# Conditioned transformer block: retention and stick-breaking attention heads, gating, feed-forward network

A Trainium2 kernel in Tile, and a series of changes to it. Each change is traced through the code, then its result is given.

The kernel computes one conditioned transformer block on 512 positions of width 1024, with most fp32 operands split into a high and a low part so that `mm3` builds a product from three matmuls. DMAs load weight pieces from `wp` by their index in `PLAN`, ScalarE and VectorE form the two parts, and TensorE accumulates in eight PSUM banks shared out as four "ps", three "z" and one "av" slot. After four retention heads, the loop `for h in range(17)` runs sixteen attention heads out of phase: `sb_turn` finishes the weights of head `h - 1`, `sb_front` and `sb_scan` start head `h`, and the `sb_out` of head `h - 1` is queued in `due` until a `gemm` reaches `k == 2`. The DRAM tiles `spill`, `gspill` and `vspill` carry results between phases. Recorded reads and writes order the engines, and a tile takes a slot of its tag at its first write, in the order of the code.

## The inputs

The reference program's inputs, by name, type and shape:

~~~text
x: float32 [1, 512, 1024]
c: float32 [1, 1024]
w_ada: float32 [1, 1024, 6144]
b_ada: float32 [1, 6144]
g_norm1: float32 [1, 1024]
w_in: float32 [1, 1024, 11264]
b_branch: float32 [1, 2048]
w_proj_sb: float32 [1, 1024, 1024]
w_proj_ret: float32 [1, 2048, 1024]
w_out: float32 [1, 1024, 1024]
g_norm2: float32 [1, 1024]
w_ffn_in: float32 [1, 1024, 5632]
w_ffn_out: float32 [1, 2816, 1024]
g_final: float32 [1024]
~~~

## The kernel

This version passes the check below. Parts that the changes do not touch are left out, as marked.

~~~python
from contextlib import ExitStack
import numpy as np
import concourse.bacc as _bacc
import concourse.bass as bass
import concourse.tile as tile
from concourse import mybir
from concourse._compat import with_exitstack
from concourse.bass_utils import run_bass_kernel_spmd
F32 = mybir.dt.float32
F32R = mybir.dt.float32r
I32 = mybir.dt.int32
AF = mybir.ActivationFunctionType
ALU = mybir.AluOpType
PSUM = bass.MemoryType.PSUM
DRAM = bass.MemoryType.DRAM
P = 128
D = 1024
S = 512
KT = D // P
SBH = 16
HD = 64
RH = 4
RK = 256
RV = 512
DFF = 2816
NF = DFF // P
EPS = 1e-6
WCOLS = 1024
C_Q, C_K, C_V = 0, 1024, 2048
C_RQ, C_RK, C_RV, C_RG, C_BR = 3072, 4096, 5120, 7168, 9216
PE_SHIFT = (0,)
FF_CHUNKS = ((0, 1), (1, 2), (3, 2), (5, 2), (7, 2), (9, 2))
def weight_plan():
    plan = []
    def add(key, src, r0, nk, cols):
        plan.append((key, src, r0, nk, cols))
    def rng(a, n):
        return [(a, n)]
    for kt in range(KT):
        add(("start", kt), "w_in", kt * P, 1, [(C_RQ, 256), (C_RK, 256), (C_RV, 512)])
    groups = [(("vg", h), (C_RV + h * RV, C_RG + h * RV)) for h in range(1, RH)] + [("sv", (C_V, C_V + 512))]
    for name, cols in groups:
        for half in range(2):
            for c in range(2):
                for piece in range(2):
                    add((name, half, c, piece), "w_in", half * 512 + piece * 256, 2, rng(cols[c], 512))
    for p in range(8):
        add(("sq", p), "w_in", 0, 8, rng(C_Q + p * P, P))
        add(("sk", p), "w_in", 0, 8, rng(C_K + p * P, P))
    for h in range(RH):
        if h:
            for half in range(2):
                for c, at in enumerate((C_RQ, C_RK)):
                    add(("qk", h, half, c), "w_in", half * 512, 4, rng(at + h * RK, RK))
        else:
            for part in range(4):
                add(("rg", 0, part), "w_in", part * 256, 2, rng(C_RG, 512))
        for i in range(4):
            add(("pr", h, i), "w_proj_ret", h * RV, 4, rng(i * 256, 256))
    for i in range(8):
        add(("ps", i), "w_proj_sb", 0, 8, rng(i * P, P))
    for g in range(2):
        for half in range(2):
            for c in range(2):
                add(("gates", g, half, c), "w_in", half * 512, 4, rng(C_BR + g * 512 + c * 256, 256))
    for i in range(8, 16):
        add(("br", i), "w_in", 0, 8, rng(C_BR + i * P, P))
    for i in range(8):
        add(("wo", i), "w_out", 0, 8, rng(i * P, P))
    for p in range(NF // 2):
        for half, c in ((0, 0), (0, 1), (1, 1), (1, 0)):
            add(("ff", p, half, c), "w_ffn_in", half * 512, 4, rng(c * DFF + p * 256, 256))
    for c, (p0, n) in enumerate(FF_CHUNKS):
        for i in range(4):
            add(("fo", c, i), "w_ffn_out", p0 * 256, 2 * n, rng(i * 256, 256))
    return plan
BUFS = dict(raw=3, araw=2, whi=4, wlo=4, h=8, q=8, v=4, s=8, qp=2, o=8, t=7, ps=4, z=3, av=1, sm=12)
PLAN = weight_plan()
WIDX = {e[0]: n for n, e in enumerate(PLAN)}
ADA = (
    [(j, 8 + j) for j in range(8)]
    + [(16 + 2 * i, 17 + 2 * i) for i in range(4)]
    + [(24 + j, 32 + j) for j in range(8)]
    + [(40 + 2 * i, 41 + 2 * i) for i in range(4)]
)
SM_BADA, SM_G1, SM_G2, SM_GF, SM_BB, SM_C, SM_N = 0, 48, 56, 64, 72, 88, 96
GEO = ((0, 0, 0, 512), (1, 0, 128, 384), (2, 0, 256, 256), (2, 256, 384, 128))
SEG = ((0, 1, 384, 896), (1, 2, 0, 0), (2, 1, 0, 512), (3, 0, 0, 0))
TGEO = ((0, 0), (1, 0), (2, 0), (1, 384))
TBANKW = (512, 512, 256)
@with_exitstack
def kernel_body(
    ctx: ExitStack,
# ... lines 94 to 100 left out
):
    nc = tc.nc
    cpool = ctx.enter_context(tc.tile_pool(name="cpool", bufs=1))
    wpool = ctx.enter_context(tc.tile_pool(name="wpool", bufs=1))
    apool = ctx.enter_context(tc.tile_pool(name="apool", bufs=1))
    pspool = ctx.enter_context(tc.tile_pool(name="pspool", bufs=8, space=PSUM))
    dpool = ctx.enter_context(tc.tile_pool(name="dpool", bufs=1, space=DRAM))
    uid = [0]
    def nm(s):
        uid[0] += 1
        return f"{s}_{uid[0]}"
    def ps():
        return pspool.tile([P, S], F32, tag="ps", bufs=BUFS["ps"], name=nm("ps"))
    def psa():
        return pspool.tile([P, S], F32, tag="av", bufs=BUFS["av"], name=nm("av"))
    def psz():
        return pspool.tile([P, S], F32, tag="z", bufs=BUFS["z"], name=nm("z"))
    def pair(tag):
        return apool.tile([P, 2, S], F32R, tag=tag, bufs=BUFS[tag], name=nm(tag))
    def tmp():
        return apool.tile([P, S], F32, tag="t", bufs=BUFS["t"], name=nm("t"))
    def otile():
        return apool.tile([P, S], F32, tag="o", bufs=BUFS["o"], name=nm("o"))
    def small(n, dt=F32):
        return cpool.tile([P, n], dt, tag=f"sm{n}{dt}", bufs=BUFS["sm"], name=nm("sm"))
    def f(ap):
        return ap.bitcast(F32)
    NCON = P + 48
    con = cpool.tile([P, NCON], F32, name="con")
    def table(src):
        t = wpool.tile([P, WCOLS], F32, tag="wlo", bufs=BUFS["wlo"], name=nm("table"))
        nc.sync.dma_start(t[:, : src.shape[1]], src)
        return t
    sm = cpool.tile([P, SM_N], F32, name="sm")
    cact = wpool.tile([P, D], F32, tag="whi", bufs=BUFS["whi"], name="cact")
    nc.sync.dma_start(sm, smalls)
    xpairs = [apool.tile([P, 2 * S], F32, tag="q", bufs=BUFS["q"], name=nm("x")) for _ in range(KT // 2)]
    xts = [xpairs[j // 2][:, j % 2 * S : j % 2 * S + S] for j in range(KT)]
    for j, two in enumerate(xpairs):
        nc.sync.dma_start(two, xT[j * P : (j + 1) * P, :])
    ident = con[:, 0:P]
    gk = con[:, P : P + 16]
    gq = con[:, P + 16 : P + 32]
    gq2 = con[:, P + 32 : P + 48]
    ones = cpool.tile([P, P], F32, name="ones")
    nc.vector.memset(ones, 1.0)
    eps = cpool.tile([P, 1], F32, name="eps")
    nc.vector.memset(eps, EPS)
    shifts = cpool.tile([P, KT], F32, name="shifts")
# ... lines 150 to 152 left out
    mod = cpool.tile([P, 48], F32, name="mod")
    ccol, g1b = mod[:, 0:KT], mod[:, KT : 2 * KT]
    negones = cpool.tile([P, P], F32R, name="negones")
    nc.vector.tensor_scalar_mul(negones, ones, -1.0)
    def load_raw(src, n, tag="raw"):
        raw = wpool.tile([P, WCOLS], F32, tag=tag, bufs=BUFS[tag], name=nm(tag))
        nc.sync.dma_start(raw[:, :n], src[:, :n])
        return raw
    def split(dst_hi, dst_lo, src, scale=1.0, eng=None):
        nc.scalar.activation(dst_hi, src, AF.Copy, scale=scale)
        if isinstance(scale, float) and scale == 1.0:
            return (eng or nc.vector).tensor_sub(dst_lo, src, f(dst_hi))
        return nc.vector.scalar_tensor_tensor(
            dst_lo, src, scale, f(dst_hi), op0=ALU.mult, op1=ALU.subtract
        )
    last_low = [None]
    due = []
    def weight(key, adding=False):
        idx = WIDX[key]
        _, _, _, nk, cols = PLAN[idx]
        nc_cols = sum(n for _, n in cols)
        n = nk * nc_cols
        raw = load_raw(wp[idx], n)
        hi = wpool.tile([P, WCOLS], F32R, tag="whi", bufs=BUFS["whi"], name=nm("whi"))
        lo = wpool.tile([P, WCOLS], F32R, tag="wlo", bufs=BUFS["wlo"], name=nm("wlo"))
        if adding:
            nc.scalar.activation(hi[:, :n], raw[:, :n], AF.Copy)
            low_dma(wp[idx][:, :n], hi[:, :n], lo[:, :n])
        else:
            last_low[0] = split(hi[:, :n], lo[:, :n], raw[:, :n])
        v = lambda t: t[:, :n].rearrange("p (k c) -> p k c", k=nk)
        return v(hi), v(lo)
    def mm(o, lhs, rhs, start, stop):
        return nc.tensor.matmul(o, lhs, rhs, start=start, stop=stop, skip_group_check=True).ins
    def mm3(o, lh, ll, rh, rl, start, stop):
        mm(o, lh, rh, start, False)
        mm(o, lh, rl, False, False)
        mm(o, ll, rh, False, stop)
    def gemm(o, w, acts, start=True, stop=True, t0=0, t1=S, ks=None):
        hi, lo = w
        n = len(acts)
        for k in ks or range(n):
            a = acts[k]
            ah, al = a if isinstance(a, tuple) else (a[:, 0, :], a[:, 1, :])
            mm3(o, hi[:, k, :], lo[:, k, :], ah[:, t0:t1], al[:, t0:t1],
                start and k == 0, stop and k == n - 1)
            if k == 2 and due:
                due.pop()()
    def ada_raw(n, tag):
        raws = []
        for half in range(2):
            raw = (apool if tag == "s" else wpool).tile([P, D], F32, tag=tag, bufs=BUFS[tag], name=nm(tag))
            nc.sync.dma_start(raw, wada[2 * n + half])
            raws.append(raw)
        return raws
    def ada(n, raws):
        pair_cols = []
        for raw, c in zip(raws, ADA[n]):
# ... lines 211 to 213 left out
            )
            nc.vector.tensor_add(mod[:, c : c + 1], col, sm[:, SM_BADA + c : SM_BADA + c + 1])
            pair_cols.append(mod[:, c : c + 1])
        return pair_cols
    def gain(scale, g):
        a = small(1)
        nc.vector.scalar_tensor_tensor(a, scale, 1.0, g, op0=ALU.add, op1=ALU.mult)
        return a
# ... lines 222 to 228 left out
    def colsum(o, sq, first=True, last=True):
        for b in range(4):
            mm(o[:, b : b + 1], sq[:, b * P : (b + 1) * P], ones[:, 0:1],
               first and b == 0, last and b == 3)
# ... lines 233 to 258 left out
    HALVES = (slice(0, 256), slice(256, 512))
# ... lines 260 to 267 left out
    def sigmoid_tables():
        return tc.keep_in_program_order(nc.scalar.preload_act_table_set("sigmoid_and_others"))
    def ln_exp_tables():
        return tc.keep_in_program_order(
            nc.scalar.preload_act_table_set("natural_log_exp_and_others")
        )
    last_diag = [None]
    def bcast(yc, o=None):
        y, cst = yc
        o = o or psz()
        for b in range(4):
            dg = cpool.tile([P, P], F32, tag="diag", bufs=3, name=nm("diag"))
# ... lines 280 to 284 left out
    def rms(o, n):
        v = small(4)
        nc.vector.tensor_scalar(v, o[:, 0:4], 1.0 / n, EPS, op0=ALU.mult, op1=ALU.add)
        return rsqrt_act(v)
# ... lines 289 to 295 left out
    def ada_load(n):
        res = {}
        for half in (1, 0) if n == 0 else (0, 1):
            raw = apool.tile([P, D], F32, tag="s", bufs=BUFS["s"], name=nm("sraw"))
# ... lines 300 to 302 left out
    def start_weight(kt):
        raw = load_raw(wp[WIDX[("start", kt)]], WCOLS)
        hi = wpool.tile([P, WCOLS], F32R, tag="whi", bufs=BUFS["whi"], name=nm("whi"))
        lo = wpool.tile([P, WCOLS], F32R, tag="wlo", bufs=BUFS["wlo"], name=nm("wlo"))
        return raw, hi, lo
    raws, wts = {}, {}
    for kt in range(2):
        raws[kt] = ada_load(kt)
        wts[kt] = start_weight(kt)
    nc.sync.dma_start(con[:, P:], consts[:, P:NCON])
    cols_, mods, ts, hs = {}, {}, {}, []
    def dot(n, half):
        col = small(1)
# ... lines 316 to 320 left out
    def dot_pe(n):
        o = ps()
        for k in range(KT):
            mm(o[:, 0:64], raws[n][0][:, k * P : (k + 1) * P], ccol[:, k : k + 1].to_broadcast([P, 64]),
               k == 0, k == KT - 1)
        cols_[n, 0] = o[:, 0:1]
    def mod_shift(n):
        sh = shifts[:, n : n + 1] if n else small(1)
        b = SM_BADA + n
        nc.scalar.activation(sh, cols_[n, 0], AF.Identity, bias=sm[:, b : b + 1])
        mods[n, 0] = sh
    def mod_gain(n):
        a = small(1)
        nc.scalar.activation(a, cols_[n, 1], AF.Identity, bias=g1b[:, n : n + 1],
                             scale=sm[:, SM_G1 + n : SM_G1 + n + 1])
        mods[n, 1] = a
    def w_hi(n):
        raw, hi, _ = wts[n]
        nc.scalar.activation(hi, raw, AF.Copy)
    def w_lo(n):
        raw, hi, lo = wts[n]
        nc.vector.tensor_sub(lo, raw, f(hi))
    ALL = slice(0, S)
    def h_t(n, hv=ALL):
        if n == len(ts):
            ts[n] = otile()
        nc.vector.scalar_tensor_tensor(ts[n][:, hv], xts[n][:, hv], mods[n, 1], r1[:, hv],
                                       op0=ALU.mult, op1=ALU.mult)
    def h_hi(n, hv=ALL):
        if n == len(hs):
            hs.append(pair("h"))
        nc.scalar.activation(hs[n][:, 0, hv], ts[n][:, hv], AF.Identity, bias=mods[n, 0])
    def h_lo(n):
        nc.vector.scalar_tensor_tensor(
            hs[n][:, 1, :], ts[n], mods[n, 0], f(hs[n][:, 0, :]), op0=ALU.add, op1=ALU.subtract
        )
    with tc.manual_schedule(engines={nc.vector.engine, nc.scalar.engine, nc.tensor.engine}):
        nc.scalar.preload_act_table_set("natural_log_exp_and_others")
        busy = ps()
        def keep_busy(n, busy=busy):
            for _ in range(n):
                mm(busy, negones, negones[:, 0:1].to_broadcast([P, S]), True, True)
        keep_busy(5)
        c = sm[:, SM_C : SM_C + KT]
        nc.scalar.activation(ccol, c, AF.Exp, scale=-1.0)
        nc.vector.tensor_scalar(ccol, ccol, 1.0, None, op0=ALU.add)
# ... lines 367 to 372 left out
        nc.vector.scalar_tensor_tensor(
            g1b, sm[:, SM_BADA + KT : SM_BADA + 2 * KT], 1.0, sm[:, SM_G1 : SM_G1 + KT],
            op0=ALU.add, op1=ALU.mult,
        )
        keep_busy(11)
        sq = {}
        for j in range(KT):
# ... lines 380 to 386 left out
            if j == 1:
                nc.vector.tensor_copy(cact[:, 0:S], cb[0])
            elif j == 6:
                nc.scalar.activation(cact[:, S:], cb[1], AF.Copy)
        s0, s1 = (psz()[:, 0:256] for _ in range(2))
        h0, h1 = HALVES
        def column_sums(o, hv, js):
            for j in js:
                mm(o, ones, sq[j][:, hv], j == 5, j == 7)
# ... lines 396 to 406 left out
        dot(1, 0)
        nc.scalar.activation(ts[0][:, h0], ts[0][:, h0], AF.Identity, bias=mods[0, 0])
        rsqrt_rows(s1, r1[:, h1])
        h_t(0, h1)
        nc.scalar.activation(ts[0][:, h1], ts[0][:, h1], AF.Identity, bias=mods[0, 0])
        hs.append(pair("h"))
        w_hi(1)
        qk_ps = [ps() for _ in range(3)] + [psa()]
        v_ps = [ps()] + [psz() for _ in range(3)]
        def qk_products(w, act, hv, start=False, stop=False, banks=range(4)):
            for i in banks:
                mm(qk_ps[i][:, hv], w[:, i * P : (i + 1) * P], act[:, hv], start, stop)
        def v_products(act, w, blocks, start=False, stop=False):
            for b in blocks:
                mm(v_ps[b], act[:, b * P : (b + 1) * P], w[:, 512:], start, stop)
        for kt in range(KT):
# ... lines 423 to 430 left out
            raw, hi, lo = wts[kt]
            ah, al = hs[kt][:, 0, :], hs[kt][:, 1, :]
            z = kt == KT - 1
            if kt == 0:
                for n, hv in enumerate(HALVES):
                    qk_products(raw, ts[0], hv, n == 0)
                    v_products(ts[0], raw, (2 * n, 2 * n + 1), True)
            elif z:
                for b in range(4):
                    v_products(ah, hi, (b,))
# ... lines 441 to 445 left out
                    qk_products(hi, al, ALL, False, True, banks=(i,))
            else:
                qk_products(hi, ah, ALL)
                qk_products(lo, ah, ALL)
                if nx + 1 in PE_SHIFT:
                    dot_pe(nx + 1)
                v_products(ah, hi, range(4))
                v_products(ah, lo, range(4))
                qk_products(hi, al, ALL, False, z)
                v_products(al, hi, range(4), False, z)
            if kt == 5:
                nc.scalar.activation(hs[0][:, 0, :], ts[0], AF.Copy)
            elif z:
                nc.vector.tensor_sub(hs[0][:, 1, :], ts[0], f(hs[0][:, 0, :]))
            if nx < KT:
                dot(nx, 1)
                mod_shift(nx)
                mod_gain(nx)
                h_t(nx)
                h_hi(nx)
                w_lo(nx)
            if nx + 1 < KT:
                w_hi(nx + 1)
    rope = table(consts[:, NCON : NCON + 2 * S])
    cosT, sinT = rope[:, 0:S], rope[:, S : 2 * S]
    o_sb = [None] * 8
    sbq, sbk, sbv = {}, {}, {}
    def sb_qk_store(p, qp, kp):
        qhl, khl = pair("qp"), pair("qp")
        split(qhl[:, 0, :], qhl[:, 1, :], qp, 0.125)
        split(khl[:, 0, :], khl[:, 1, :], kp)
        kt_ = pair("q")
        for hf in range(2):
            r = slice(hf * HD, hf * HD + HD)
            qt = pair("q")
            nc.sync.dma_start(f(qt[0:HD]), f(qhl[r]))
            nc.sync.dma_start(f(qt[HD:P]), f(qhl[r]))
            nc.sync.dma_start(f(kt_[0:HD, hf, :]), f(khl[r, 0, :]))
            nc.sync.dma_start(f(kt_[HD:P, hf, :]), f(khl[r, 1, :]))
            sbq[2 * p + hf] = qt
            sbk[2 * p + hf] = kt_[:, hf, :]
    def sb_qk(p):
        qp, kp = ps(), ps()
        gemm(qp, weight(("sq", p)), hs)
        gemm(kp, weight(("sk", p)), hs)
        low = last_low[0]
        sb_qk_store(p, qp, kp)
        return low
    def causal(t, c):
        ap = t[:, :, c : c + P]
        nc.gpsimd.affine_select(
            ap, ap, pattern=[[0, 2], [1, P]], compare_op=ALU.is_ge, fill=0.0, base=0, channel_multiplier=-1
        )
    def sticks():
        sets = []
        for _ in range(2):
            big, rest = [raw_quarter("s") for _ in range(2)], tmp()
            for t in big:
                nc.gpsimd.memset(t[:, 511:1024:512], 0.0)
                nc.gpsimd.memset(t[:, 895:896], 0.0)
            nc.gpsimd.memset(rest[:, 255:512:256], 0.0)
            sets.append((big[0], rest[:, 0:256], big[1], rest[:, 256:512]))
        return sets
    def sb_front(h):
        q, k = sbq[h], sbk[h]
        z = [psz(), psz(), psz()]
        for i, bank, c, _ in reversed(SEG):
            w = (i + 1) * P
            for n in range(2):
                head_pe[h] = mm(z[bank][:, c : c + w], q[:, n, i * P : (i + 1) * P], k[:, 0:w],
                                n == 0 and c == 0, n == 1)
        n4, n1, b4, b1 = stick_sets[h % 2]
        for segs in ((3,), (2, 0), (1,)):
            for (t4, t1), scale in (((n4, n1), -1.0), ((b4, b1), 1.0)):
                for i, bank, c, at in (SEG[i] for i in segs):
# ... lines 521 to 529 left out
    def sb_turn(n4, n1, b4, b1):
        at = [ps(), ps(), psa()]
        for i, _, _, a in reversed(SEG):
            t = b1 if i == 1 else b4
# ... lines 534 to 538 left out
        for bank in (1,0,2):
            w = TBANKW[bank]
            avs[bank] = hl = pair("s")
            ins = split(hl[:, 0, :w], hl[:, 1, :w], at[bank][:, :w])
        return avs, ins
    def sb_out(h, avs):
# ... lines 545 to 555 left out
        own, oth = (slice(0, HD), slice(HD, P)) if hf == 0 else (slice(HD, P), slice(0, HD))
        nc.sync.dma_start(u2[own], u[oth])
        late_sums.append((o_sb[h // 2], own, u, u2))
    late_sums = []
    def sb_sums():
        while late_sums:
            dst, own, u, u2 = late_sums.pop()
            nc.vector.tensor_add(dst[own], u[own], u2[own])
    head_pe = {}
    def rotary(p1, p2):
        res = []
        for c1, c2, op in ((cosT, sinT, ALU.subtract), (sinT, cosT, ALU.add)):
# ... lines 568 to 570 left out
            nc.vector.tensor_tensor(m1, m1, m2, op=op)
            hl = pair("q")
            split(hl[:, 0, :], hl[:, 1, :], m1)
            res.append(hl)
        return res
    def tok_proj_wide(banks, ws):
        for part, key in enumerate(ws):
            hi, lo = weight(key)
            for k in range(2):
                h = hs[2 * part + k]
                a, z = part == 0 and k == 0, part == 3 and k == 1
                for b in range(4):
# ... lines 583 to 586 left out
    def ret_v(banks):
        vt = [pair("v") for _ in range(4)]
        for t, o in zip(vt, banks):
            split(t[:, 0, :], t[:, 1, :], o)
        return vt
    def ret_scores(h, qk):
        q1, q2, k1, k2 = qk
        z = [psz(), psz(), psz()]
        st = {}
        for j in (3, 2, 1, 0):
            bank, c, t0, w = GEO[j]
            js = slice(j * P, (j + 1) * P)
            for n, (q, k) in enumerate(((q1, k1), (q2, k2))):
                mm3(z[bank][:, c : c + w], k[:, 0, js], k[:, 1, js], q[:, 0, t0:S], q[:, 1, t0:S],
                    n == 0 and j != 2, n == 1)
        for j in (3, 2, 1, 0):
            bank, c, t0, w = GEO[j]
            if bank not in st:
                st[bank] = pair("s")
            hl = st[bank]
            split(hl[:, 0, c : c + w], hl[:, 1, c : c + w], z[bank][:, c : c + w],
                  gk[:, h * 4 + j : h * 4 + j + 1])
        for bank, c, _, _ in reversed(GEO):
            causal(st[bank], c)
        return st
# ... lines 612 to 618 left out
    def ret_out(h, st, vt):
        banks = [psz(), psz(), psz(), psa()]
        ssq = small(4)
        for b, o in enumerate(banks):
            for j in range(b + 1):
                bank, c, t0, _ = GEO[j]
                at = c + b * P - t0
                x, y = (st[bank][:, i, at : at + P] for i in range(2))
                mm(o, x, vt[j][:, 0, :], j == 0, False)
                mm(o, x, vt[j][:, 1, :], False, False)
                mm(o, y, vt[j][:, 0, :], False, j == b)
            nc.scalar.activation(tmp(), o, AF.Square, accum_out=ssq[:, b : b + 1])
        return banks, ret_scale(h, ssq)
    def ret_silu(h):
        banks = [ps() for _ in range(4)]
        tok_proj_wide(banks, [("rg", h, part) for part in range(4)])
        sgs = []
# ... lines 636 to 640 left out
    def ret_gate(h, banks, y, sgs, between=lambda: None):
        for b, (o, sg) in enumerate(zip(banks, sgs)):
            nc.vector.scalar_tensor_tensor(sg, o, y[:, b : b + 1], sg, op0=ALU.mult, op1=ALU.mult)
        ys = []
        for e, o in enumerate((psz(), psz(), psz(), psa())):
            for b, sg in enumerate(sgs):
                nc.tensor.transpose(o[:, b * P : (b + 1) * P], sg[:, e * P : (e + 1) * P], ident)
            hl = pair("s")
            ins = split(hl[:, 0, :], hl[:, 1, :], o)
            ys.append(hl)
            between()
        return ys
    spill = dpool.tile([8, P, S], F32, name="spill")
    gspill = dpool.tile([8, P, S], F32, name="gspill")
    vspill = dpool.tile([8, P, 2, S], F32, name="vspill")
    def ret_proj(h, ys, before=lambda i: None):
        for i in range(4):
            before(i)
            hi, lo = weight(("pr", h, i))
            for c in range(2):
                o = ps()
                gemm(o, (hi[:, :, c * P : (c + 1) * P], lo[:, :, c * P : (c + 1) * P]), ys)
                t = otile()
                nc.scalar.activation(t, o, AF.Copy)
# ... lines 665 to 668 left out
    def gate(i):
        o = ps()
        gemm(o, weight(("br", i), True), hs)
        two = wpool.tile([P, WCOLS], F32, tag="araw", bufs=BUFS["araw"], name=nm("g"))
        g = two[:, :S]
        nc.scalar.activation(g, o, AF.Sigmoid, bias=sm[:, SM_BB + i : SM_BB + i + 1])
        return g, two[:, S:]
    def ret_mix(d):
        g, r = gate(8 + d)
        nc.sync.dma_start(r, spill[d])
        late_mixes.append((d, g, r))
    late_mixes = []
    def ret_mixed():
        while late_mixes:
            d, g, r = late_mixes.pop()
            nc.vector.tensor_mul(g, g, r)
            nc.sync.dma_start(spill[d], g)
    gains2 = []
    later = list(range(8, 24))
    def ada_early(tag="araw"):
        n = later.pop(0)
        return n, ada_raw(n, tag)
    def ada_after(ins, loaded=None):
        with tc.issue_after(ins.ins):
            n, raws = loaded or ada_early()
            sh, sc = ada(n, raws)
            if 12 <= n < 20:
                j = n - 12
                gains2.append((gain(sc, sm[:, SM_G2 + j : SM_G2 + j + 1]), sh))
    def quarter(tag):
        return pair(tag).rearrange("p a b -> p (a b)")
    def tiles(t):
        return t.rearrange("p (k c) -> p k c", k=4)
    def raw_quarter(tag):
        return apool.tile([P, 2 * S], F32, tag=tag, bufs=BUFS[tag], name=nm(tag))
    def wtile(tag):
        if tag in ("s", "h", "q", "v"):
            return quarter(tag)
        return wpool.tile([P, WCOLS], F32R, tag=tag, bufs=BUFS[tag], name=nm(tag))
    def low_dma(src, hi, lo):
        nc.scalar.activation(lo, f(hi), AF.Copy, scale=-1.0)
        nc.gpsimd.dma_start(lo, src.bitcast(F32R), accum_op=ALU.add)
        return hi, lo
    def split_dma(src, hi, lo):
        return low_dma(src, high(src, hi), lo)
    def high(t, hi):
        nc.scalar.activation(hi, t, AF.Copy)
        return hi
    def low(t, hi, lo):
        last_low[0] = nc.vector.tensor_sub(lo, t, f(hi))
        return hi, lo
    def sv_acts():
        def part_of(lo, kh, th):
            return [hs[4 * kh + k][:, lo, th * 256 : th * 256 + 256] for k in range(4)]
# ... lines 723 to 725 left out
        def part_h(kh, th):
            return [(ts[4 * kh + k][:, th * 256 : th * 256 + 256], shift(4 * kh + k)) for k in range(4)]
        def shift(n):
            return shifts[:, n : n + 1]
        def parts(t, tag):
            n = 2 if tag == "o" else 4
            his, los = [], []
            for k in range(0, 4, n):
                hi, lo = (
                    apool.tile([P, n * 256], F32R, tag=tag, bufs=BUFS[tag], name=nm(tag)) for _ in range(2)
# ... lines 736 to 752 left out
        both = cpool.tile([P, 4], F32, name="both")
# ... lines 754 to 769 left out
    def sv_raw(name, half, c, piece, tag):
        if tag == "s":
            r = raw_quarter(tag)
        else:
            r = wpool.tile([P, WCOLS], F32, tag=tag, bufs=BUFS[tag], name=nm(tag))
        nc.sync.dma_start(r, wp[WIDX[name, half, c, piece]])
        return r
    def sv_parts(raw, dma=False, tags=("whi", "wlo")):
        hi, lo = wtile(tags[0]), wtile(tags[1])
        return split_dma(raw, hi, lo) if dma else low(raw, high(raw, hi), lo)
# ... lines 780 to 794 left out
    def sv_store(n, hc, srcs):
        for g in range(2):
            vt = vts[2 * hc + g, n] = pair("v" if hc == 0 else "s")
            for b in range(2):
                t4 = vt[:, b, :].rearrange("p (r s d) -> p r s d", r=2, s=4)
                src = srcs[b][:, g * 256 : g * 256 + 256].rearrange("p (r s d) -> p r s d", r=2, s=2)
                split(t4[:, :, 0:4:3, :], t4[:, :, 1:3, :], src)
            if hc:
                nc.sync.dma_start(vspill[2 * g + n], f(vt))
    rvts, rsgs = {}, {}
    def rv_store(n, hc, srcs):
        for b in range(2):
# ... lines 807 to 810 left out
            else:
                vt = rvts[2 * n + b] = pair("v")
                split(vt[:, 0, :], vt[:, 1, :], srcs[b])
    PI = range(2)
    def sub(a, b, out):
        for x, y, o in zip(a, b, out):
            nc.vector.tensor_sub(o, x, y)
    def seven(name, h, gate, store, scores=lambda: None, outs=lambda: None, first=False, early=3):
        w1, b11, b12, b22 = [], [], [], []
        def ahead(i):
            if i == 0 and not b11:
                b11.extend(sv_raw(name, 0, 0, n, "s") for n in PI)
                b12.extend(sv_raw(name, 0, 1, n, "araw") for n in PI)
            elif i == 1 and not w1:
                w1.extend(sv_parts(r, False, ("whi", "wlo") if first else "vv") for r in b11)
            elif i == 2:
                b22.extend(sv_raw(name, 1, 1, n, "s") for n in PI)
            elif i == 3 and not first:
                sub(b12, b11, b11)
        def copied(z, us):
            for t, o in zip(us, z):
                nc.scalar.activation(t, o, AF.Copy)
            return us
        if first:
            ahead(0)
            ahead(1)
            x = sv_product("A11", w1)
        ys = gate()
        ret_proj(h, ys, ahead)
        b21 = [sv_raw(name, 1, 0, n, "raw") for n in PI]
        if first:
            sub(b12, b11, b11)
        sub(b22, b12, b12)
        sub(b22, b11, b22)
        if not first:
            x = sv_product("A11", w1)
        z = copied(x, [ps() for _ in PI])
        w2 = [sv_parts(r) for r in b21]
        loaded = [ada_early("s") for _ in range(early)]
        w6 = [sv_parts(t) for t in b22]
        sub(b21, b22, b21)
        store(0, 0, sv_product("A12", w2, x))
        w5 = [sv_parts(t) for t in b11]
        for two in loaded:
            ada_after(last_low[0], two)
        sv_product("S2", w6, z)
        u2 = copied(z, [tmp() for _ in PI])
        w7 = [sv_parts(t) for t in b12]
        v = sv_product("S1", w5)
        b22 = [sv_raw(name, 1, 1, n, "s") for n in PI]
        w4 = [sv_parts(t) for t in b21]
        sv_product("S3", w7, z)
        c22 = copied(z, [tmp() for _ in PI])
        scores()
        for t, o in zip(c22, v):
            nc.vector.tensor_add(t, t, o)
        store(1, 1, c22)
        w3 = [sv_parts(t) for t in b22]
        store(1, 0, sv_product("A22", w4, z))
        outs()
        for t, o in zip(u2, sv_product("S4", w3, v)):
            nc.vector.tensor_add(t, t, o)
        store(0, 1, u2)
# ... lines 874 to 881 left out
    def quarters(key, between, late, biases=(None, None)):
        def load(half, c, tag):
            r = wpool.tile([P, WCOLS], F32, tag=tag, bufs=BUFS[tag], name=nm(tag))
            nc.sync.dma_start(r, wp[WIDX[(*key, half, c)]])
            return r
        def turned(t):
            return t.rearrange("p (f h c) -> p h f c", f=2, h=2)
        def as_two(o):
            return o.rearrange("p (f c) -> p f c", f=2)
        def take(out, o, bias):
            if bias is None:
                return nc.scalar.activation(out, as_two(o), AF.Copy)
            for f_ in PI:
                nc.scalar.activation(out[:, f_], as_two(o)[:, f_], AF.Identity, bias=bias[f_])
        b11, b12 = (load(0, c, "araw") for c in PI)
        b21, b22 = (load(1, c, "raw") for c in PI)
        w1 = sv_parts(b11)
# ... lines 899 to 902 left out
        nc.vector.tensor_sub(b22, b22, b11)
        x, z, v = ps(), ps(), ps()
        quarter_product("A11", w1, x, True)
        nc.scalar.activation(z, x, AF.Copy)
# ... lines 907 to 929 left out
        yield out2
        quarter_product("A22", w4, z)
        take(t1[:, 1], z, biases[0])
        yield out1
    def ret_qk(h, between):
        k, q = (rotary(t[:, 0:S], t[:, S:]) for t in quarters(("qk", h), between, h == 1))
        return q + k
    def early_gates(g):
        col = SM_BB + 4 * g
        biases = [[sm[:, col + 2 * c + f_ : col + 2 * c + f_ + 1] for f_ in PI] for c in PI]
        for c, t in zip((1, 0), quarters(("gates", g), lambda: None, False, biases)):
            d = 4 * g + 2 * c
            nc.sync.dma_start(gspill[d : d + 2].rearrange("k p c -> p k c"), t.rearrange("p (k c) -> p k c", k=2))
    qk = rotary(*qk_ps[:2]) + rotary(*qk_ps[2:])
    vt = ret_v(v_ps)
    st = ret_scores(0, qk)
    sgs = ret_silu(0)
    steps = sv_acts()
    sacts = next(steps)
    for _ in steps:
        pass
    outs = ret_out(0, st, vt)
    for h in range(3):
        ys = []
        qk = ret_qk(h + 1, lambda: ys.extend(ret_gate(h, *outs, sgs)))
        st, outs = {}, []
        vt = lambda: [rvts[b] for b in range(4)]
        if h:
            early_gates(h - 1)
        seven(("vg", h + 1), h, lambda: ys, rv_store, lambda: st.update(ret_scores(h + 1, qk)),
              lambda: outs.extend(ret_out(h + 1, st, vt())), early=3 if h else 1)
        sgs = [rsgs[b] for b in range(4)]
    table_load = []
    def last_gate():
        ys = ret_gate(3, *outs, sgs)
        table_load.append(sigmoid_tables())
        return ys
    seven("sv", 3, last_gate, sv_store, first=True, early=2)
    act_table = table_load[0]
    diag = table(consts[:, NCON + 2 * S :])
    stick_sets = sticks()
    def sb_v(g):
        sbv[g] = [pair("v") for _ in PI]
        for n, vt in enumerate(sbv[g]):
            nc.sync.dma_start(f(vt), vspill[2 * (g - 2) + n])
    sbv.update({g: [vts[g, n] for n in PI] for g in PI})
    mixes = [(ret_mix, d) for d in range(8)]
    def mix(n):
        for _ in range(n):
            fn, d = mixes.pop(0)
            fn(d)
    for p in PI:
        low_ = sb_qk(p)
        for _ in range(1):
            ada_after(low_)
    fronts = {}
    def heads(h):
        with tc.issue_after(act_table.ins):
            ins = act_table
            if h:
                if h % 8 == 1 and h > 8:
                    sb_v(2)
                    sb_v(3)
                avs, ins = sb_turn(*fronts.pop(h - 1))
            if h < 16:
                fronts[h] = sb_front(h)
                sb_scan(*fronts[h])
            with tc.issue_after(ins.ins):
                sb_sums()
                ret_mixed()
            if h:
                if h % 2:
                    o_sb[h // 2] = otile()
                due.append(lambda: sb_out(h - 1, avs))
    for h in range(17):
        heads(h)
        p = h // 2 + 2
        if p > 7:
            mix(1)
            if h == 16:
                ret_mixed()
            if h == 16:
                sb_sums()
        elif h in (5, 9, 11):
            mix(1)
        else:
            low_ = sb_qk(p)
            if h in (2, 4, 6):
                ada_after(low_)
    acts = []
    for j in range(8):
        hl = pair("q" if j < 4 else "s")
        split(hl[:, 0, :], hl[:, 1, :], o_sb[j])
        acts.append(hl)
    ms = []
    for d in range(8):
        o = ps()
        gemm(o, weight(("ps", d)), acts)
        r, t = tmp(), tmp()
        nc.sync.dma_start(r, spill[d])
        nc.sync.dma_start(t, gspill[d])
        nc.scalar.activation(t, t, AF.Sigmoid)
        nc.vector.tensor_mul(t, t, o)
        nc.vector.tensor_add(t, t, r)
        hl = pair("h")
        ins = split(hl[:, 0, :], hl[:, 1, :], t)
        ms.append(hl)
        if later:
            ada_after(ins)
    ln_exp_tables()
    def half_colsum(sq, half):
        o = psz()
        for b in range(2):
            c = half.start + b * P
            mm(o[:, b : b + 1], sq[:, c : c + P], ones[:, 0:1], b == 0, b == 1)
        return o
    def half_scale(o, then=lambda: None):
# ... lines 1047 to 1051 left out
        for b in range(2):
            dg = cpool.tile([P, P], F32, tag="diag", bufs=3, name=nm("diag"))
# ... lines 1054 to 1061 left out
    def half_rms(sq, half):
        return half_bcast(half_scale(half_colsum(sq, half)))
# ... lines 1064 to 1069 left out
    for d in range(8):
        x1[d] = otile()
        nc.sync.dma_start(x1[d], xT[d // 2 * P : (d // 2 + 1) * P, d % 2 * S : d % 2 * S + S])
    acts7 = {}
    def parted(t):
        return t.rearrange("p (k h c) -> p k h c", k=2, h=2)
# ... lines 1076 to 1089 left out
    def act7(key, k):
        t = acts7[key][k // 2]
        c = k % 2 * S
        return t[:, c : c + 256], t[:, c + 256 : c + S], t[:, c : c + S]
    WIDE, LOWD = 2, (2,)
    ready = {}
    raws_of, sums_of = {}, {}
    def load_ff(p, half, c, tag):
        if tag in ("h", "q"):
            r = raw_quarter(tag)
            nc.sync.dma_start(r, wp[WIDX["ff", p, half, c]])
            return r
        r = wpool.tile([P, WCOLS], F32, tag=tag, bufs=BUFS[tag], name=nm(tag))
        nc.sync.dma_start(r, wp[WIDX["ff", p, half, c]])
        return r
    SUM = {5: ((0, 1), (0, 0)), 6: ((1, 1), 5), 4: ((1, 0), 6), 7: ((1, 1), (0, 1))}
    def load_raws(p, quarters):
        raw = raws_of.setdefault(p, {})
        for q in quarters:
            if q not in raw:
                raw[q] = load_ff(p, *q, "araw" if q[1] else "raw")
    def sums(p, **tags):
        raw, t = raws_of[p], sums_of.setdefault(p, {})
# ... lines 1113 to 1118 left out
    def prepare(p, n, tags=None):
        if n < 3:
            load_raws(p, [(n - 1, 0)])
            hi, lo = (wtile(t) for t in tags or " sh"[n] * 2)
            raw = raws_of[p][n - 1, 0]
            w = (low(raw, high(raw, hi), lo) if p >= WIDE and n in LOWD else
                 low_dma(wp[WIDX["ff", p, n - 1, 0]], high(raw, hi), lo))
        elif n == 3:
            raw = raws_of[p][1, 1] if p >= WIDE else load_ff(p, 1, 1, "raw")
            w = low(raw, high(raw, wtile("whi")), wtile("wlo"))
        else:
            t = sums_of[p][n]
            w = low(t, high(t, wtile("whi")), wtile("wlo"))
        ready[p, n] = w
    def prepare_item(it):
# ... lines 1134 to 1139 left out
        if p > 1 and n == (5 if p >= WIDE else 6):
            sums(p, t5="s", t6="s")
        elif p > 1 and n == 7:
            sums(p, t7="h")
        elif n == 4 and 4 not in sums_of[p]:
            sums(p, t4="h")
        prepare(p, n)
        if p > 1 and n == 1:
            load_raws(p, [(0, 1), (1, 1)])
        elif n == 2 and 6 in sums_of.get(p, {}):
            sums(p, t4="h")
    SEVEN = {1: "A11", 2: "A12", 3: "S4", 4: "A22", 5: "S1", 6: "S2", 7: "S3"}
# ... lines 1152 to 1287 left out
    def run_out(c, i, j):
        o = psa() if j else psz()
        gemm(o, ready["out", c, i].pop(0), ff_acts[c])
        residual(2 * i + j, o, 40)
    NP, NC, AHEAD = NF // 2, len(FF_CHUNKS), 4
    chunk_of = {p: c for c, (p0, n) in enumerate(FF_CHUNKS) for p in range(p0, p0 + n)}
    ff_acts = {c: [] for c in range(NC)}
    FIRST = [(0, 1), (0, 2), (1, 1), (0, 4), (1, 2), (0, 6), (0, 5), (0, 7)]
# ... lines 1296 to 1342 left out
        def wo(d, hv, ks):
            gemm(banks[d][:, hv], wts[d], ms, t0=hv.start, t1=hv.stop, ks=ks)
        def square(d, hv):
            sq = tmp()[:, 0:256]
            nc.scalar.activation(sq, x1[d][:, hv], AF.Square)
            return sq
        def add_square(sq, hv):
            nc.vector.tensor_add(acc[:, hv], acc[:, hv], sq)
# ... lines 1351 to 1495 left out
    FULL, LAST = range(3), range(3, 8)
# ... lines 1497 to 1504 left out
    with tc.manual_schedule(engines={nc.vector.engine, nc.scalar.engine, nc.tensor.engine}):
        banks = {d: ps() if d < 7 else psa() for d in LAST}
        def out_half(d, hv, ks=None):
            gemm(banks[d][:, hv], wts[d], acts, t0=hv.start, t1=hv.stop, ks=ks)
        def out_sq(d, hv):
            sq = tmp()[:, 0:256]
            nc.scalar.activation(sq, x1[d][:, hv], AF.Square)
            return sq
        r = tmp()
        gfh = cpool.tile([P, P], F32, tag="diag", bufs=3, name=nm("gfh"))[:, 0:8]
# ... lines 1515 to 1521 left out
        fin = {
            (hv.start, half): wpool.tile([P, WCOLS], F32, tag=tag, bufs=BUFS[tag], name=nm("fin"))
# ... lines 1524 to 1526 left out
        def gained(d, hv):
            piece = fin[hv.start, d // 4][:, d % 4 * 256 : d % 4 * 256 + 256]
            nc.scalar.activation(piece, x1[d][:, hv], AF.Copy, scale=gfh[:, d : d + 1])
        def norm(d):
            two = fin[0, d // 4][:, d % 4 * 256 : (d % 4 + 2) * 256].rearrange("p (k t) -> p k t", k=2)
            nc.vector.tensor_mul(two, two, r[:, h0].unsqueeze(1).to_broadcast([P, 2, 256]))
            nc.sync.dma_start(columns[d * P : (d + 2) * P, :].rearrange("(k p) t -> p k t", k=2), two)
        def row_sums(o, sq, first=False, last=False):
            for b in range(2):
                mm(o[:, b : b + 1], sq[:, b * P : (b + 1) * P], ones[:, 0:1], first and b == 0, last and b == 1)
# ... lines 1537 to 1545 left out
        def out_h1(d):
            residual(d, banks[d], 40, h1)
            sqs[d] = out_sq(d, h1)
# ... lines 1549 to 1648 left out
def kernel(**inputs):
# ... lines 1650 to 1652 left out
    aps = [nc.dram_tensor(n, a.shape, mybir.dt.from_np(a.dtype), kind="ExternalInput").ap()
           for n, a in ins.items()]
    o = nc.dram_tensor("out_0_dram", (D, S), F32, kind="ExternalOutput").ap()
# ... lines 1656 to 1663 left out
~~~

## The check

Each version is built for the chip and then run in the instruction-level simulator with its race detector on. The run must end, and the outputs must be finite and agree with the reference within bounds. A version can fail by a data race (a PSUM bank conflict among them), a semaphore race, a deadlock, NaN or inf, wrong values, a read of memory that it has not written, or a refusal by the build. The simulator fills memory that was never written with NaN and refuses most reads of bytes that still belong to an earlier tile. Tile gives a tile its slot at its first write; tiles of one tag take their slots in the order in which the code first writes them, while other ready work may be reordered; a deadlock over slots is found when the kernel is built.

## Change 1, to the kernel above

~~~diff
--- before.py
+++ after.py
@@ -470,9 +470,8 @@
     cosT, sinT = rope[:, 0:S], rope[:, S : 2 * S]
     o_sb = [None] * 8
     sbq, sbk, sbv = {}, {}, {}
-    def sb_qk_store(p, qp, kp):
-        qhl, khl = pair("qp"), pair("qp")
-        split(qhl[:, 0, :], qhl[:, 1, :], qp, 0.125)
+    def sb_qk_store(p, qhl, kp):
+        khl = pair("qp")
         split(khl[:, 0, :], khl[:, 1, :], kp)
         kt_ = pair("q")
         for hf in range(2):
@@ -484,13 +483,20 @@
             nc.sync.dma_start(f(kt_[HD:P, hf, :]), f(khl[r, 1, :]))
             sbq[2 * p + hf] = qt
             sbk[2 * p + hf] = kt_[:, hf, :]
+    def sb_q(p):
+        o = ps()
+        gemm(o, weight(("sq", p)), hs)
+        hl = pair("qp")
+        split(hl[:, 0, :], hl[:, 1, :], o, 0.125)
+        return hl
+    def sb_k(p, qhl):
+        o = ps()
+        gemm(o, weight(("sk", p)), hs)
+        low = last_low[0]
+        sb_qk_store(p, qhl, o)
+        return low
     def sb_qk(p):
-        qp, kp = ps(), ps()
-        gemm(qp, weight(("sq", p)), hs)
-        gemm(kp, weight(("sk", p)), hs)
-        low = last_low[0]
-        sb_qk_store(p, qp, kp)
-        return low
+        return sb_k(p, sb_q(p))
     def causal(t, c):
         ap = t[:, :, c : c + P]
         nc.gpsimd.affine_select(
@@ -1010,12 +1016,13 @@
                 ret_mixed()
             if h == 16:
                 sb_sums()
-        elif h in (5, 9, 11):
-            mix(1)
+        elif h % 2:
+            low_ = sb_k(p, qp)
+            if h in (1, 3, 5):
+                ada_after(low_)
+            mix(h in (7, 9, 11))
         else:
-            low_ = sb_qk(p)
-            if h in (2, 4, 6):
-                ada_after(low_)
+            qp = sb_q(p)
     acts = []
     for j in range(8):
         hl = pair("q" if j < 4 else "s")
~~~

The change splits `sb_qk` into `sb_q` and `sb_k`, run at even and odd `h` in the head loop, and moves the `ada_after` calls to odd `h` and the `mix` call at 5 to 7. Two things are to be checked: whether `qhl` keeps its "qp" slot from `sb_q` until `sb_qk_store` has copied it, and whether a `gemm` in every iteration issues the `sb_out` waiting in `due`.

The "qp" tag has two slots. `sb_q(p)` at even `h` fills one with `hl`, and `sb_k(p, qp)` at `h + 1`, where `h // 2 + 2` is the same p, fills the other with `khl`. The `heads` call between them has no printed request for that tag. `sb_qk_store` copies `qhl` out in four DMAs ahead of the next `sb_q`, so the slot returns. Those copies need "q" tiles, three per pair: pair p is stored at h = 2p - 3, when only pair p - 1's three are still to be read, which makes six of eight. `sb_front` reads pair p at h = 2p.

Below 12, even `h` has the `gemm` in `sb_q` and odd `h` the one in `sb_k`. From 12 to 16, `mix(1)` reaches the `gemm` in `gate`. Each runs over the eight entries of `hs` and passes `k == 2`, so `due` never holds more than one entry. Four "s" slots of `sticks()` and three of `avs` make seven, and a later `sb_turn` waits only for an `sb_out` already ahead of it. `mix` at 7, 9, 11 and 12 to 16 uses all eight entries.

Verdict: it passes the check.

Result: the version passed the check.

## Change 2, to the kernel above

~~~diff
--- before.py
+++ after.py
@@ -63,7 +63,7 @@
         for half in range(2):
             for c in range(2):
                 add(("gates", g, half, c), "w_in", half * 512, 4, rng(C_BR + g * 512 + c * 256, 256))
-    for i in range(8, 16):
+    for i in range(16):
         add(("br", i), "w_in", 0, 8, rng(C_BR + i * P, P))
     for i in range(8):
         add(("wo", i), "w_out", 0, 8, rng(i * P, P))
@@ -954,8 +954,6 @@
         qk = ret_qk(h + 1, lambda: ys.extend(ret_gate(h, *outs, sgs)))
         st, outs = {}, []
         vt = lambda: [rvts[b] for b in range(4)]
-        if h:
-            early_gates(h - 1)
         seven(("vg", h + 1), h, lambda: ys, rv_store, lambda: st.update(ret_scores(h + 1, qk)),
               lambda: outs.extend(ret_out(h + 1, st, vt())), early=3 if h else 1)
         sgs = [rsgs[b] for b in range(4)]
@@ -973,12 +971,19 @@
         for n, vt in enumerate(sbv[g]):
             nc.sync.dma_start(f(vt), vspill[2 * (g - 2) + n])
     sbv.update({g: [vts[g, n] for n in PI] for g in PI})
-    mixes = [(ret_mix, d) for d in range(8)]
+    def sb_mix(d):
+        o = ps()
+        gemm(o, weight(("br", d)), hs)
+        g = wpool.tile([P, WCOLS], F32, tag="araw", bufs=BUFS["araw"], name=nm("g"))[:, :S]
+        nc.scalar.activation(g, o, AF.Identity, bias=sm[:, SM_BB + d : SM_BB + d + 1])
+        nc.sync.dma_start(gspill[d], g)
+    mixes = [(sb_mix, d) for d in range(8)] + [(ret_mix, d) for d in range(8)]
     def mix(n):
         for _ in range(n):
             fn, d = mixes.pop(0)
             fn(d)
     for p in PI:
+        mix(1)
         low_ = sb_qk(p)
         for _ in range(1):
             ada_after(low_)
@@ -1005,13 +1010,11 @@
         heads(h)
         p = h // 2 + 2
         if p > 7:
-            mix(1)
-            if h == 16:
-                ret_mixed()
+            mix(2)
             if h == 16:
                 sb_sums()
         elif h in (5, 9, 11):
-            mix(1)
+            mix(2) if h > 5 else mix(0)
         else:
             low_ = sb_qk(p)
             if h in (2, 4, 6):
~~~

The change replaces `early_gates` with eight `sb_mix` entries in `mixes`, reschedules the `mix` calls, and drops the `ret_mixed()` call after the last `mix`. Two things are to be checked: whether every `late_mixes` entry is multiplied into `spill[d]` before the `("ps", d)` loop loads it, and whether each `sb_out` in `due` is issued before `sb_turn` needs the "s" slots of its `avs`.

`mixes` has sixteen entries. The `mix` calls pop two before the head loop, none at h = 5, two each at 9 and 11, and two each from 12 to 16, sixteen in all. `ret_mix` entries 6 and 7 are popped at h = 16, after the last `ret_mixed()` in `heads(16)`, so they stay in `late_mixes` and `spill[6]` and `spill[7]` miss their gates. That is a fault of values, met only when a built kernel runs.

The build stops sooner. `heads(5)` appends `sb_out(4, avs)` to `due`, and `mix(0)` issues no `gemm`. `sticks()` holds four of the eight "s" slots and head 4's `avs` three. In `heads(6)`, `sb_turn` for head 5 takes the eighth for its first pair, and its second `split` has no slot.

The slots are freed by `sb_out(4, avs)`. `sb_qk(5)` pops `sb_out(5, avs)` first and head 4's entry second, so head 4's tiles queue behind head 5's in each tag. Head 5's call needs the missing pair, and head 5's `psa()` keeps the only "av" slot until its third split. Each waits for the other.

Verdict: it deadlocks.

Result: the version deadlocked.

~~~text
DeadlockException: Deadlock detected!
Tile s_934_4979 (needed by I-4980, InstActivation from kernel.py::162) is waiting for a slot of tag 's' of pool 'apool' (bufs=8); all of that tag's slots are held by s_741_3973, s_742_3974, s_744_3981, s_745_3982, s_923_4929, s_924_4932, s_925_4935, s_933_4976.
Tile av_944_5025 (needed by I-5026, InstMatmult from kernel.py::186) is waiting for a slot of tag 'av' of pool 'pspool' (bufs=1); all of that tag's slots are held by av_932_4965.
Tile v_1015_5405 (needed by I-5407, InstDMACopy from kernel.py::972) is waiting for a slot of tag 'v' of pool 'apool' (bufs=4); all of that tag's slots are held by v_1013_5401, v_1014_5402, v_703_3746, v_737_3928.
[cut]
~~~

## Change 3, to the kernel above

~~~diff
--- before.py
+++ after.py
@@ -63,7 +63,7 @@
         for half in range(2):
             for c in range(2):
                 add(("gates", g, half, c), "w_in", half * 512, 4, rng(C_BR + g * 512 + c * 256, 256))
-    for i in range(8, 16):
+    for i in range(16):
         add(("br", i), "w_in", 0, 8, rng(C_BR + i * P, P))
     for i in range(8):
         add(("wo", i), "w_out", 0, 8, rng(i * P, P))
@@ -954,8 +954,6 @@
         qk = ret_qk(h + 1, lambda: ys.extend(ret_gate(h, *outs, sgs)))
         st, outs = {}, []
         vt = lambda: [rvts[b] for b in range(4)]
-        if h:
-            early_gates(h - 1)
         seven(("vg", h + 1), h, lambda: ys, rv_store, lambda: st.update(ret_scores(h + 1, qk)),
               lambda: outs.extend(ret_out(h + 1, st, vt())), early=3 if h else 1)
         sgs = [rsgs[b] for b in range(4)]
@@ -973,7 +971,13 @@
         for n, vt in enumerate(sbv[g]):
             nc.sync.dma_start(f(vt), vspill[2 * (g - 2) + n])
     sbv.update({g: [vts[g, n] for n in PI] for g in PI})
-    mixes = [(ret_mix, d) for d in range(8)]
+    def sb_mix(d):
+        o = ps()
+        gemm(o, weight(("br", d)), hs)
+        g = wpool.tile([P, WCOLS], F32, tag="araw", bufs=BUFS["araw"], name=nm("g"))[:, :S]
+        nc.scalar.activation(g, o, AF.Identity, bias=sm[:, SM_BB + d : SM_BB + d + 1])
+        nc.sync.dma_start(gspill[d], g)
+    mixes = [(sb_mix, d) for d in range(8)] + [(ret_mix, d) for d in range(8)]
     def mix(n):
         for _ in range(n):
             fn, d = mixes.pop(0)
~~~

The change replaces `early_gates` with eight `sb_mix` entries placed ahead of the `ret_mix` entries in `mixes`, and keeps the existing `mix` calls. Two things are to be checked: whether each `gspill[d]` holds its biased gate before the `("ps", d)` loop loads it, and whether the `mix` calls reach every `ret_mix` entry, so that each `spill[d]` is multiplied by its gate.

`sb_mix(d)` multiplies `hs` by `weight(("br", d))`, whose keys `range(16)` now supplies, adds the bias column `SM_BB + d` and stores the result in `gspill[d]`. The `mix` calls stand at h = 5, 9 and 11 and at each h from 12 to 16, one entry each, eight in all. `mixes.pop(0)` takes from the front, so they run `sb_mix` for d = 0 to 7, the last at h = 16. The `("ps", d)` loop comes after it, loads each slice and applies `AF.Sigmoid`, so `gspill` holds.

The list has sixteen entries, and the eight pops end where the `ret_mix` entries begin. `gate(8 + d)` is called only from `ret_mix`, so no retention gate is computed. `late_mixes` stays empty, and every `ret_mixed()`, the one at h = 16 included, loops over nothing.

`spill[d]` therefore keeps its ungated contents for all eight d. The loop loads it into `r`, and `nc.vector.tensor_add(t, t, r)` adds it whole. Each `sb_mix` still has a `gemm` for `due`, so nothing blocks, and wrong sums enter `ms`.

Verdict: it gives wrong values.

Result: the version gave wrong values.

~~~text
output 0 (1, 512, 1024): relative error 6.260e-01 (under 2e-2 is asked for); farthest at (0, 318, 821): -0.13695448637008667 for -20.28721809387207
~~~
